# A change to a kernel

A Trainium2 kernel in Tile. Each change is traced through the code before it is run; then its result is given, and at the end why.

## The inputs

From the reference program:

~~~python
D_MODEL = 1024
BATCH = 1
SEQ = 256
DEPTH = 2
CHUNK = 64
MEM_LEN = 256
Q_BLOCK = 128
N_MIXERS = 2
DA_HEADS = 6
DA_HEAD_DIM = 64
DA_WIDTH = DA_HEADS * 2 * DA_HEAD_DIM
HG_HEADS = 6
HG_KEY_DIM = 128
HG_VAL_DIM = 128
HG_KEY_WIDTH = HG_HEADS * HG_KEY_DIM
HG_VAL_WIDTH = HG_HEADS * HG_VAL_DIM
MEM_HEADS = 4
MEM_HEAD_DIM = 64
MEM_WIDTH = MEM_HEADS * MEM_HEAD_DIM
MIX_WIDTH = DA_WIDTH + MEM_WIDTH
D_FF_DENSE = 2816
N_EXPERTS = 8
TOP_K = 2
D_FF_EXPERT = 3584
EPS = 1e-6
MASK_VALUE = -1e30
N_A = (DEPTH + 1) // 2
N_B = DEPTH // 2
F32 = jnp.float32
RET_HEADS = 4
RET_DK = 256
RET_DV = 512
RET_CHUNK = 128
MLA_HEADS = 8
MLA_NOPE = 128
MLA_ROPE = 64
MLA_V = 128
MLA_Q_RANK = 256
MLA_KV_RANK = 256
ATTN_Q_BLOCK = 128
MOBA_HEADS = 16
MOBA_DH = D_MODEL // MOBA_HEADS
MOBA_BLOCK = 256
MOBA_TOPK = 3
MOBA_Q_CHUNK = 32
ROPE_THETA = 10000.0
LN_EPS = 1e-5
RMS_EPS = 1e-6
NEG = -1e30
DN_ALPHA = (2.0 * DEPTH) ** 0.25
DN_BETA = (8.0 * DEPTH) ** -0.25
N_ODD = DEPTH // 2
def setup_inputs(seed=0):
    out = dict(first_inputs(seed))
    for name, value in second_inputs(seed + 1).items():
        if name != "x":
            out[name + "_2"] = value
    for name, value in third_inputs(seed + 2).items():
        if name != "x":
            out[name + "_3"] = value
    return out
def setup_inputs(seed=0):
    import zlib
    import numpy as np
    out = dict(_drawn_inputs(seed))
    spreads = {}
    factors = {'a_mem_norm': 8.0,
     'b_out_norm': 3.324,
     'b_mem_norm': 8.0,
     'q_norm_even_2': 8.0,
     'kv_norm_even_2': 8.0,
     'norm_post_3': 2.958,
     'mlstm_conv_b_3': 2.692}
    for name, (base, spread) in spreads.items():
        noise = np.random.default_rng([zlib.crc32(name.encode()), seed]).standard_normal(out[name].shape)
        drawn = base * np.exp(spread * noise) if base else spread * noise
        out[name] = __import__('jax').numpy.asarray(drawn.astype(out[name].dtype))
    for name, factor in factors.items():
        out[name] = (out[name] * factor).astype(out[name].dtype)
    return out
~~~

## The kernel

This version passes the check below. Parts that the changes do not touch are left out, as marked.

~~~python
import math
from contextlib import ExitStack
import numpy as np
import concourse.bass as bass
import concourse.tile as tile
from concourse import mybir
from concourse._compat import with_exitstack
F32 = mybir.dt.float32
FR = mybir.dt.float32r
BF = mybir.dt.bfloat16
I32 = mybir.dt.int32
U32 = mybir.dt.uint32
# ... lines 13 to 16 left out
MUL, ADD, SUB, MAX, MIN = ALU.mult, ALU.add, ALU.subtract, ALU.max, ALU.min
P = 128
S = 256
D = 1024
# ... lines 21 to 23 left out
def constants():
    i = np.arange(P)
    c = {}
    c["ident"] = f32(np.eye(P))
# ... lines 28 to 64 left out
class Kern:
    def __init__(self, ctx, tc, ins, cst, out):
# ... lines 67 to 69 left out
        self.V, self.A, self.G, self.T = nc.vector, nc.scalar, nc.gpsimd, nc.tensor
        self.n = 0
        mk = lambda name, bufs, **k: ctx.enter_context(tc.tile_pool(name=name, bufs=bufs, **k))
        self.cp = mk("cp", 1)
        self.xp = mk("xp", 1)
        self.wp = mk("wp", 1)
        self.kp = mk("kp", 1)
        self.sm = mk("sm", 4)
        self.tp = mk("tp", 1)
        self.ps = mk("ps", 1, space=bass.MemoryType.PSUM)
        self.NRAW, self.NHI, self.NLO, self.NK, self.NW = 3, 3, 3, 4, 5
        self.XM = 1
        self.x = self.xp.tile([P, 2, D], F32, name="x")
        self.added, self.turn = (None, 0), 0
        self.later, self.pace, self.spreading = [], 0, False
        self.setup()
    def spread(self, n):
        if not self.spreading:
            self.spreading = True
            for _ in range(min(n, len(self.later))):
                self.later.pop(0)()
            self.spreading = False
    def nm(self, s="t"):
        self.n += 1
        return f"{s}{self.n}"
    def small(self, n, dtype=F32, tag=None):
        return self.sm.tile([P, n], dtype, name=self.nm("s"), tag=tag or f"s{n}", bufs=6)
    def w2(self, shape=(P, 512), dtype=F32, tag="w2", bufs=None):
        return self.tp.tile(list(shape), dtype, name=self.nm("w"), tag=tag, bufs=bufs or self.NW)
    def bank(self, tag, shape=(P, 512), dtype=F32):
        return self.ps.tile(list(shape), dtype, name=self.nm("p"), tag="mm" if tag == "mm" else "q", bufs=4)
    def load(self, dst, src, eng=None):
        (eng or self.nc.sync).dma_start(dst, src)
    def const(self, name, pool=None, shape=None, dtype=F32):
        t = (pool or self.cp).tile(list(shape or self.c[name].shape), dtype, name=self.nm("c"))
        self.load(t, self.c[name])
        return t
    def bcast(self, src, n, pool, eng=None):
        t = pool.tile([P, n], F32, name=self.nm("b"))
        self.load(t, bass.AP(tensor=src.tensor, offset=src.offset, ap=[[0, P], [1, n]]), eng)
        return t
    def setup(self):
        self.ident = self.const("ident")
        self.gains = {}
        self.mem = self.load_mem()
    def load_mem(self):
        mem = self.big("kl", (P, 2, D))
        for m in range(2):
            self.load(mem[:, m], self.i["mem"][0, m * P:(m + 1) * P, :])
        return mem
    def columns(self, specs, pool=None):
# ... lines 121 to 130 left out
        for g in groups:
            tot = g[-1][3] + g[-1][2]
            r = self.w2((P, P))
            for key, ap, n, at in g:
                self.load(r[at:at + n, :], bass.AP(tensor=ap.tensor, offset=ap.offset, ap=[[P, n], [1, P]]))
            pt = self.bank("tp")
            self.T.transpose(pt[:, :tot], r[:tot, :], self.ident[:tot, :tot])
            t = pool.tile([P, tot], F32, name=self.nm("g"))
            self.V.tensor_copy(t, pt[:, :tot])
            for key, ap, n, at in g:
                self.gains[key] = t[:, at:at + n]
    def rsq(self, v, scale=1.0, eps=0.0, mk=None):
        V = self.V
        n = v.shape[1]
        h, y, t = (mk() if mk else self.small(n, tag=f"r{n}") for _ in range(3))
        V.tensor_scalar(y, v, float(scale), float(eps), op0=MUL, op1=ADD)
        V.tensor_scalar(h, y, -0.5, None, op0=MUL)
        V.tensor_scalar(y.bitcast(I32), y.bitcast(I32), 1, None, op0=ALU.arith_shift_right)
# ... lines 149 to 163 left out
    def ktile(self):
        a = self.kp.tile([P, 8, S], FR, name=self.nm("kh"), tag="kh", bufs=self.NK)
        b = self.kp.tile([P, 8, S], FR, name=self.nm("kl"), tag="kl", bufs=self.NK)
        return a, b
    def big(self, which, shape, dtype=F32):
        return self.kp.tile(list(shape), dtype, name=self.nm("big"), tag=which, bufs=self.NK)
    def to_k(self, src, nk, kt, k0=0, gain=None, bias=None, scale=1.0):
        hi, lo = kt
        step = 1 if gain is not None else 2
        for k in range(0, nk, step):
            kk = min(step, nk - k)
            pt = self.bank("tp")
            pv = pt.rearrange("p (k t) -> p k t", t=S)
            for j in range(kk):
                for m in range(2):
                    self.T.transpose(pv[:, j, m * P:(m + 1) * P], src[:, m, (k + j) * P:(k + j + 1) * P], self.ident)
            h, l = hi[:, k0 + k:k0 + k + kk], lo[:, k0 + k:k0 + k + kk]
            if bias is not None:
# ... lines 182 to 188 left out
            elif gain is not None:
# ... lines 190 to 192 left out
            elif scale != 1.0:
                self.A.activation(h, pv[:, :kk], AF.Copy, scale=scale)
                self.V.scalar_tensor_tensor(l, pv[:, :kk], scale, h.bitcast(F32), op0=MUL, op1=SUB)
            else:
                self.A.activation(h, pv[:, :kk], AF.Copy)
                self.V.tensor_tensor(l, pv[:, :kk], h.bitcast(F32), SUB)
    def slot(self):
        pool, n = self.added
        self.turn = (self.turn + 1) % (self.NRAW + n)
        if self.turn < n:
            return pool.tile([P, 2048], F32, name=self.nm("raw"), tag="raw", bufs=n)
        return self.wp.tile([P, 2048], F32, name=self.nm("raw"), tag="raw", bufs=self.NRAW)
    def plain(self, parts, nk, w):
        raw = self.slot()
        rv = raw[:, :nk * w].rearrange("p (k c) -> p k c", k=nk)
        at = 0
        for ap in parts:
            wi = ap.shape[1]
            self.load(rv[:, :, at:at + wi], ap.rearrange("(k p) c -> p k c", p=P))
            at += wi
        return raw
    def weights(self, parts, nk, w):
        n = nk * w
        raw = self.plain(parts, nk, w)[:, :n]
        hi = self.wp.tile([P, 2048], FR, name=self.nm("whi"), tag="whi", bufs=self.NHI)[:, :n]
        lo = self.wp.tile([P, 2048], FR, name=self.nm("wlo"), tag="wlo", bufs=self.NLO)[:, :n]
        self.A.activation(hi, raw, AF.Copy)
        self.V.tensor_tensor(lo, raw, hi.bitcast(F32), SUB)
        self.spread(self.pace)
        return hi.rearrange("p (k c) -> p k c", k=nk), lo.rearrange("p (k c) -> p k c", k=nk)
    def linear(self, kts, nkt, parts, w, ms=((0, P), (P, P)), bias=None, k_first=0):
        out = [self.bank("mm") for _ in ms]
        step = max(1, min(nkt, 2048 // w))
        if bias is not None:
            for o, (a, n) in zip(out, ms):
                self.T.matmul(o[:n, :w], self.ones2[:, :n], bias, start=True, stop=False)
        for k0 in range(0, nkt, step):
            nk = min(step, nkt - k0)
            wh, wl = self.weights([ap[k0 * P:(k0 + nk) * P, :] for ap in parts], nk, w)
            for o, (a, n) in zip(out, ms):
                for k in range(nk):
                    kh, kl = kts[(k0 + k) // 8]
                    kk = (k0 + k) % 8
                    first, last = k0 + k == 0 and bias is None, k0 + k == nkt - 1
                    self.T.matmul(o[:n, :w], kh[:, kk, a:a + n], wh[:, k], start=first, stop=False)
                    self.T.matmul(o[:n, :w], kh[:, kk, a:a + n], wl[:, k], start=False, stop=False)
                    self.T.matmul(o[:n, :w], kl[:, kk, a:a + n], wh[:, k], start=False, stop=last)
        return out
    def linear_fm(self, kt, ap):
        wh, wl = self.weights([ap], 8, S)
        o = self.bank("mm", (P, 2, S))
        for b in range(2):
            sl = slice(b * P, (b + 1) * P)
            for k in range(8):
                self.T.matmul(o[:, b], wh[:, k, sl], kt[0][:, k], start=(k == 0), stop=False)
                self.T.matmul(o[:, b], wh[:, k, sl], kt[1][:, k], start=False, stop=False)
                self.T.matmul(o[:, b], wl[:, k, sl], kt[0][:, k], start=False, stop=(k == 7))
        return o
    def split_bias(self):
        b = self.w2((120, 124))
        hi = self.w2((120, 124), FR, tag="w1", bufs=2)
        self.load(b, self.i["b_in_3"][0].rearrange("(r c) -> r c", r=120))
        self.V.tensor_copy(hi, b)
        self.V.tensor_tensor(b, b, hi.bitcast(F32), SUB)
        dp = self.ctx.enter_context(self.tc.tile_pool(name="dp", bufs=1, space=bass.MemoryType.DRAM))
        self.brow = dp.tile([2, 14880], F32, name="brow")
        self.load(self.brow[0].rearrange("(r c) -> r c", r=120), hi.bitcast(F32))
        self.load(self.brow[1].rearrange("(r c) -> r c", r=120), b)
    def bias_rows(self, cols):
        r = self.p3.tile([2, 512], FR, name=self.nm("br"), tag="br", bufs=2)
        at = 0
        for c, w in cols:
            self.load(r[:, at:at + w].bitcast(F32), self.brow[:, c:c + w])
            at += w
        return r[:, :at]
    def residual(self, kts, nkt, W):
        for n in range(2):
            o = self.linear(kts, nkt, [W[:, n * 512:(n + 1) * 512]], 512)
            for m in range(2):
                xs = self.x[:, m, n * 512:(n + 1) * 512]
                self.V.tensor_tensor(xs, xs, o[m], ADD)
    def softmax_rows(self, s, G, p, sums):
        nb = self.small(G)
        self.V.tensor_reduce(nb, s, AX.X, MAX, negate=True)
        for g in range(G):
            self.A.activation(p[:, g], s[:, g], AF.Exp, bias=nb[:, g:g + 1], accum_out=sums[:, g:g + 1])
    def causal(self, m, heads, po, dv, sums):
        nk = P * (m + 1)
        G = 512 // nk
        T = self.T
        for h0 in range(0, len(heads), G):
            hs = heads[h0:h0 + G]
            n = len(hs)
            s = self.bank("at", (P, G, nk))
            for j, (qk, _) in enumerate(hs):
                for i, (q, k) in enumerate(qk):
                    T.matmul(s[:, j], q[:, m * P:(m + 1) * P], k[:, :nk], start=(i == 0), stop=False)
                T.matmul(s[:, j, m * P:], self.identb, self.causal_b, start=False, stop=True)
            p = self.w2((P, G, nk))
            self.softmax_rows(s[:, :n], n, p, sums[:, h0:h0 + n])
# ... lines 293 to 296 left out
    def mem_attention(self, kT, v, qT, cat, at):
        for m in range(2):
            o = self.bank("at")
            rr = self.small(4)
            for j in range(2):
                s = self.bank("at", (P, 2, S))
                sl = slice(64 * j, 64 * j + 64)
                for b in range(2):
                    self.T.matmul(s[:, b], qT[sl, b, m * P:(m + 1) * P], kT[sl, b, :], start=True, stop=True)
                p = self.w2((P, 2, S))
                sums = self.small(2)
                self.softmax_rows(s, 2, p, sums)
                self.V.reciprocal(rr[:, j:4:2], sums)
# ... lines 310 to 318 left out
    def transposed(self, blocks, eng=None, bufs=None, tag="w2"):
        pt = self.bank("tp", (P, 4, P))
        for j, b in enumerate(blocks):
            self.T.transpose(pt[:, j], b, self.ident)
# ... lines 323 to 329 left out
    def mem_side(self, pool, gain, W):
        mem = self.mem or self.load_mem()
        self.mem = None
        r = self.rsq(self.sumsq(mem, D), 1.0 / D, 1e-6)
        mk = self.ktile()
        self.to_k(mem, 8, mk, gain=self.gains[gain])
# ... lines 336 to 344 left out
    def fm(self, src, nb, dst, scale=None, offs=None):
        offs = offs or [b * P for b in range(nb)]
        for b0 in range(0, nb, 2):
# ... lines 348 to 350 left out
            for b in range(n):
                for m in range(2):
                    self.T.transpose(pv[:, b, m * P:(m + 1) * P], src[:, m, offs[b0 + b]:offs[b0 + b] + P], self.ident)
            if scale is None:
# ... lines 355 to 357 left out
    def block1_mix_a(self):
        I, V, A, T, tc = self.i, self.V, self.A, self.T, self.tc
        with tc.tile_pool(name=self.nm("pa"), bufs=1) as pool:
            W = I["a_w_in"][0]
            self.added = (pool, 1)
            kT_m, v_m = self.mem_side(pool, "a_mem_norm", I["a_w_mem_kv"][0])
            for m in range(2):
                self.load(self.x[:, m], I["x"][0, m * P:(m + 1) * P, :])
            dist = self.const("dist", pool)
            lv = pool.tile([P, 4, 64], F32, name="lamv")
            for j, n in enumerate(("a_lam_q1", "a_lam_k1", "a_lam_q2", "a_lam_k2")):
                ap = I[n]
                self.load(lv[:, j], bass.AP(tensor=ap.tensor, offset=ap.offset, ap=[[0, P], [1, 64]]))
# ... lines 371 to 380 left out
            xk = self.ktile()
            self.to_k(self.x, 8, xk, gain=self.gains["a_norm_mix"])
            rstd = self.rsq(self.sumsq(self.x, D), 1.0 / D, 1e-6)
            ck = self.ktile()
            rq = self.small(2)
            V.tensor_scalar(rq, rstd, 0.125, None, op0=MUL)
            o = self.linear([xk], 8, [W[:, 2304:2560]], 256)
# ... lines 388 to 395 left out
            for g in range(3):
# ... lines 397 to 400 left out
                for j in range(3):
                    c0 = 768 * j + S * g
                    o = self.linear([xk], 8, [W[:, c0:c0 + S]], S)
                    t = v if j == 2 else qk[j]
                    for m in range(2):
                        A.activation(t[:, m], o[m][:, :S], AF.Copy, scale=(rq if j == 0 else rstd)[:, m:m + 1])
# ... lines 407 to 409 left out
                for m in range(2):
                    nk = P * (m + 1)
                    sb = self.big("kh" if m == 0 else "kl", (P, 2, 2, S))
                    for j in range(2):
                        s = self.bank("at", (P, 2, S))
                        sl = slice(64 * j, 64 * j + 64)
                        for h in range(2):
                            T.matmul(s[:, h, :nk], qT[sl, h, m * P:(m + 1) * P], kT[sl, h, :nk], start=True, stop=True)
                        for h in range(2):
                            slope = 2.0 ** (-8.0 * (2 * g + h + 1) / 6)
                            V.scalar_tensor_tensor(sb[:, h, j, :nk], dist[:, m, :nk], -slope, s[:, h, :nk],
# ... lines 421 to 423 left out
                    nb, sums = self.small(4), self.small(4)
                    for h in range(2):
                        V.tensor_reduce(nb[:, 2 * h:2 * h + 2], sb[:, h, :, :nk], AX.X, MAX, negate=True)
                        for j in range(2):
                            A.activation(sb[:, h, j, :nk], sb[:, h, j, :nk], AF.Exp, bias=nb[:, 2 * h + j:2 * h + j + 1],
                                         accum_out=sums[:, 2 * h + j:2 * h + j + 1])
                    r = self.small(4)
                    V.reciprocal(r, sums)
                    V.tensor_copy(r0, r[:, 0:4:2])
                    aa = self.w2((P, 2, S))
                    for h in range(2):
                        cf = self.small(1)
                        V.scalar_tensor_tensor(cf, sums[:, 2 * h:2 * h + 1], neglam, r[:, 2 * h + 1:2 * h + 2],
                                               op0=MUL, op1=MUL)
                        V.scalar_tensor_tensor(aa[:, h, :nk], sb[:, h, 1, :nk], cf, sb[:, h, 0, :nk], op0=MUL, op1=ADD)
# ... lines 439 to 445 left out
            self.residual([ck], 8, I["a_w_out"][0])
            self.added = (None, 0)
    def head_rms(self, po, H, r0, gain, dst, gate=None):
        V, A = self.V, self.A
# ... lines 450 to 453 left out
        if r0 is not None:
# ... lines 455 to 457 left out
        if r0 is not None:
            V.tensor_tensor(f, f, r0, MUL)
        for h in range(H):
            V.scalar_tensor_tensor(dst[:, h * P:(h + 1) * P], po[:, h * P:(h + 1) * P], f[:, h:h + 1],
                                   gain if gate is None else gate[:, h * P:(h + 1) * P], op0=MUL, op1=MUL)
    def block1_dense(self):
        I, V, A = self.i, self.V, self.A
        W, Wd = I["dense_w_gate_up"][0], I["dense_w_down"][0]
        F = 2816
        xk = self.ktile()
# ... lines 468 to 475 stand in the diff
        while f < F:
            w = min(512, F - f)
            nb = w // P
            go = self.linear(kts, 8, [W[:, f:f + w]], w, ms)
            uo = self.linear(kts, 8, [W[:, F + f:F + f + w]], w, ms)
            for m, (a, n) in enumerate(ms):
                sg = self.w2((P, 512))
                sc = 1.0 if rstd is None else rstd[:n, m:m + 1]
                A.activation(sg[:n, :w], go[m][:n, :w], AF.Silu, scale=sc)
                V.scalar_tensor_tensor(sg[:n, :w], uo[m][:n, :w], sc, sg[:n, :w], op0=MUL, op1=MUL)
                pt = self.bank("tp", (P, 4, P))
                for b in range(nb):
                    T.transpose(pt[:, b, :n], sg[:n, b * P:(b + 1) * P], self.ident[:n, :n])
                k0 = f // P
                b = 0
                while b < nb:
                    kt, kk = hk[(k0 + b) // 8], (k0 + b) % 8
                    e = min(nb - b, 8 - kk)
                    h, l = kt[0][:, kk:kk + e, a:a + n], kt[1][:, kk:kk + e, a:a + n]
                    A.activation(h, pt[:, b:b + e, :n], AF.Copy)
                    V.tensor_tensor(l, pt[:, b:b + e, :n], h.bitcast(F32), SUB)
                    b += e
            f += w
    def block1_mix_b(self):
        I, V, A, T, G, tc = self.i, self.V, self.A, self.T, self.G, self.tc
        with tc.tile_pool(name=self.nm("pb"), bufs=1) as pool:
            W = I["b_w_in"][0]
            stage = self.big("kh", (P, 2, 8, P))
            self.load(stage, self.c["levels"])
            levels = self.big("kl", (P, 2, 8, P), FR)
            V.tensor_copy(levels, stage)
            stage = self.big("kh", (P, 7 * 64 + P))
            self.load(stage, self.c["levsel"])
# ... lines 509 to 513 left out
            xk = self.ktile()
            self.to_k(self.x, 8, xk, gain=self.gains["b_norm_mix"])
            rstd = self.rsq(self.sumsq(self.x, D), 1.0 / D, 1e-6)
            rq = self.small(2)
            V.tensor_scalar(rq, rstd, 0.125, None, op0=MUL)
            ck = self.ktile()
            fz = self.big("kh", (P, 2, 768))
            kk = self.big("kl", (P, 2, 768))
            for n in range(2):
                o = self.linear([xk], 8, [W[:, 768 + 384 * n:768 + 384 * (n + 1)]], 384)
                for m in range(2):
                    sl = slice(384 * n, 384 * (n + 1))
                    z, k = fz[:, m, sl], kk[:, m, sl]
                    A.activation(z, o[m][:, :384], AF.Copy, scale=rstd[:, m:m + 1])
                    A.activation(k, z, AF.Abs)
                    A.activation(k, k, AF.Exp, scale=-1.0)
            o = self.linear([xk], 8, [W[:, 3072:3328]], S)
# ... lines 531 to 533 left out
            ln = self.big("kh", (P, 2, 768))
# ... lines 535 to 538 left out
            fh = self.big("kh", (P, 2, 768), FR)
# ... lines 540 to 547 left out
            for g in range(3):
# ... lines 549 to 552 left out
                o = self.linear([xk], 8, [W[:, c0:c0 + S], W[:, 1536 + c0:1536 + c0 + S]], 512)
                for m in range(2):
                    A.activation(q[:, m], o[m][:, :S], AF.Copy, scale=rstd[:, m:m + 1])
                    A.activation(v[:, m], o[m][:, S:], AF.Copy, scale=rstd[:, m:m + 1])
                o = self.linear([xk], 8, [W[:, 2304 + c0:2304 + c0 + S]], S)
                for m in range(2):
                    A.activation(gt[:, m], o[m][:, :S], AF.Copy, scale=rstd[:, m:m + 1])
# ... lines 560 to 570 left out
                for h in range(2):
                    at = pool.tile([P, 3, P], F32, name=self.nm("at"), tag="at", bufs=2)
                    ats.append(at)
                    V.memset(at, 0.0)
                    fs = slice(c0 + h * P, c0 + (h + 1) * P)
                    for half in range(2):
                        e = pool.tile([P, 2, 4, P], F32, name=self.nm("e"), tag="e", bufs=2)
                        for m in range(2):
                            d = self.bank("at", (P, 4, P))
                            for f in (fh, fl):
                                T.matmul(d, f[:, m, fs], levels[:, m, 4 * half:4 * half + 4], start=f is fh, stop=f is fl)
# ... lines 582 to 602 left out
                    for m in range(2):
                        ts = slice(m * P, (m + 1) * P)
# ... lines 605 to 609 left out
                for h, at in enumerate(ats):
                    hs = slice(h * P, (h + 1) * P)
# ... lines 612 to 617 left out
            self.residual([ck], 8, I["b_w_out"][0])
    def moe(self):
        I, V, A, T, G, tc = self.i, self.V, self.A, self.T, self.G, self.tc
        E, F = 8, 3584
        with tc.tile_pool(name=self.nm("pe"), bufs=1) as pool:
# ... lines 623 to 625 left out
            self.load(rt, I["moe_router"][0].rearrange("(k p) e -> p k e", p=P))
            gr = self.big("kl", (P, D))
            self.load(gr, bass.AP(tensor=I["moe_norm"].tensor, offset=I["moe_norm"].offset, ap=[[0, P], [1, D]]))
            gain = self.gains["moe_norm"]
            V.tensor_tensor(rt, rt, gain.unsqueeze(2).to_broadcast([P, 8, E]), MUL)
            lp = [self.bank("mm") for _ in range(2)]
            for k in range(0, 8, 2):
                pt = self.bank("tp", (P, 2, S))
                for j in range(2):
                    for m in range(2):
                        T.transpose(pt[:, j, m * P:(m + 1) * P], self.x[:, m, (k + j) * P:(k + j + 1) * P], self.ident)
# ... lines 637 to 641 left out
            rstd = self.rsq(self.sumsq(self.x, D), 1.0 / D, 1e-6)
            sel = pool.tile([P, 2, E], F32, name="sel")
            cmb = pool.tile([P, 2, E], F32, name="cmb")
            for m in range(2):
                lg, mx, fx = self.small(E), self.small(8), self.small(8)
                ix = self.small(8, U32, tag="ix")
                V.tensor_scalar(lg, lp[m][:, :E], rstd[:, m:m + 1], None, op0=MUL)
# ... lines 649 to 674 left out
            V.tensor_copy(mi, most)
            t = self.big("kh", (P, 2, D))
            th, tl = (pool.tile([P, 2, D], FR, name=self.nm("t")) for _ in range(2))
            for m in range(2):
                V.scalar_tensor_tensor(t[:, m], self.x[:, m], rstd[:, m:m + 1], gr, op0=MUL, op1=MUL)
                A.activation(th[:, m], t[:, m], AF.Copy)
# ... lines 681 to 691 stand in the diff
        pool, th, tl, sel, cmb, rk, iota = self.moe_state
        def places():
            g = pool.tile([P, 2, 2, P], FR, name=self.nm("g"), tag="g", bufs=2)
            for m in range(2):
                for j in range(2):
                    V.tensor_scalar(g[:, m, j], iota[:, base:base + P], rk[:, m, e + j:e + j + 1], sel[:, m, e + j:e + j + 1],
# ... lines 698 to 708 left out
        def back(j):
            gf = out["g"].bitcast(F32)
            pt = self.bank("tp", (P, 4, P))
            for m in range(2):
                T.transpose(pt[:, m], gf[:, m, j], self.ident)
# ... lines 714 to 722 left out
    def expert_slots(self, base):
        I, V, A, T, G = self.i, self.V, self.A, self.T, self.G
        E, F = 8, 3584
        got = {}
        for f in self.gather(0, base, got):
            f()
        for e in range(E):
            j = e % 2
            if j == 0:
                cur, got = got, {}
            elif e < E - 1:
                self.later += self.gather(e + 1, base, got)
            self.pace = 1
            W, Wd = I["moe_w_gate_up"][0, e], I["moe_w_down"][0, e]
            xk = tuple(t[:, :, j * P:(j + 1) * P] for t in cur["x"])
            gT, w = cur["back", j]
            hk = [self.ktile() for _ in range(2)]
            halves = [(a[:, :, s:s + P], b[:, :, s:s + P]) for a, b in hk for s in (0, P)]
            self.swiglu([xk], W, F, None, halves, ((0, P),))
            for n in range(2):
                o = self.linear(halves, F // P, [Wd[:, n * 512:(n + 1) * 512]], 512, ((0, P),))[0]
                yh, yl = self.w2(dtype=FR), self.w2(dtype=FR)
                A.activation(yh, o, AF.Copy, scale=w)
                V.scalar_tensor_tensor(yl, o, w, yh.bitcast(F32), op0=MUL, op1=SUB)
                def scatter(m, n=n, yh=yh, yl=yl, gT=gT):
                    o = self.bank("tp")
                    T.matmul(o, gT[:, m], yh, start=True, stop=False)
                    T.matmul(o, gT[:, m], yl, start=False, stop=True)
                    xs = self.x[:, m, n * 512:(n + 1) * 512]
                    V.tensor_tensor(xs, xs, o, ADD)
                self.later += [lambda m=m, f=scatter: f(m) for m in range(2)]
            if e == E - 1:
                self.spread(len(self.later))
        self.pace = 0
    def angles(self):
        I, V, A = self.i, self.V, self.A
        self.cos = self.bp.tile([P, 2, 160], F32, name="cos")
        self.sin = self.bp.tile([P, 2, 160], F32, name="sin")
        inv = self.w2((P, 160))
        c = self.c["inv"]
        self.load(inv, bass.AP(tensor=c.tensor, offset=c.offset, ap=[[0, P], [1, 160]]))
        pi = self.small(2, I32, tag="posi")
        self.load(pi, I["positions_2"][0].rearrange("(m p) -> p m", p=P))
# ... lines 766 to 770 left out
        big = 12582912.0
# ... lines 772 to 775 left out
        V.tensor_scalar(k, a, 1.0 / two_pi, big, op0=MUL, op1=ADD)
        V.tensor_scalar(k, k, -big, None, op0=ADD)
# ... lines 778 to 786 left out
        V, G = self.V, self.G
# ... lines 788 to 797 left out
        self.A.activation(dst, o, AF.Copy, scale=scale)
        th = self.w2((P, n))
        self.A.activation(th, dst, AF.Tanh, scale=0.5)
        self.V.scalar_tensor_tensor(dst, th, 1.0, dst, op0=ADD, op1=MUL)
    def block2_even(self):
        I, V, A, T, G, tc = self.i, self.V, self.A, self.T, self.G, self.tc
        W = I["w_in_even_2"][0]
        fn = self.big("kl", (P, D))
        self.load(fn, bass.AP(tensor=I["final_norm"].tensor, offset=I["final_norm"].offset, ap=[[0, P], [1, D]]))
        with tc.tile_pool(name=self.nm("pv"), bufs=1) as pool:
            f4 = lambda *sh: pool.tile([P, *sh], F32, name=self.nm("f"), tag="f4", bufs=6)
            f2 = lambda *sh: pool.tile([P, *sh], F32, name=self.nm("f"), tag="f2", bufs=4)
            xk = self.ktile()
            self.to_k(self.x, 8, xk, gain=self.gains["final_norm"])
            rstd = pool.tile([P, 2], F32, name="rstd")
            V.tensor_copy(rstd, self.rsq(self.sumsq(self.x, D), 1.0 / D, 1e-6))
            for m in range(2):
                V.scalar_tensor_tensor(self.x[:, m], self.x[:, m], rstd[:, m:m + 1], fn, op0=MUL, op1=MUL)
            lat = f4(2, 512)
            o = self.linear([xk], 8, [W[:, 6144:6656]], 512)
            for m in range(2):
                A.activation(lat[:, m], o[m], AF.Copy, scale=rstd[:, m:m + 1])
            mg = self.big("kh", (P, 2, D))
# ... lines 821 to 823 left out
            for w in (384, 352, 352):
                o = self.linear([xk], 8, [W[:, at:at + w]], w)
                for m in range(2):
                    c = 64 if at == 6656 else 0
                    if c:
                        A.activation(kpe[:, m, 64:], o[m][:, :64], AF.Copy, scale=rstd[:, m:m + 1])
                    g0 = at + c - 6720
                    self.gate(o[m][:, c:w], mg[:, m, g0:g0 + w - c], rstd[:, m:m + 1])
# ... lines 832 to 841 left out
            self.to_k(lat, 2, lk, 0, gain=self.gains["q_norm"])
            self.to_k(lat[:, :, S:], 2, lk, 2, gain=self.gains["kv_norm"])
# ... lines 844 to 852 left out
            for hf in range(2):
# ... lines 854 to 859 left out
                kv = self.big("kl", (P, 2, D))
# ... lines 861 to 876 left out
                for m in range(2):
# ... lines 878 to 880 left out
                    sums, r = self.small(4), self.small(4)
                    self.causal(m, heads, po, P, sums)
                    V.reciprocal(r, sums)
                    V.tensor_scalar(r, r, 0.5, None, op0=MUL)
                    for h in range(4):
                        hs = slice(h * P, (h + 1) * P)
# ... lines 887 to 890 left out
            self.load(dec, self.c["decay"])
            rk = self.small(2, tag="rk")
            V.tensor_scalar(rk, rstd, 1.0 / 16, None, op0=MUL)
            ckr = [self.ktile() for _ in range(2)]
            for h in range(4):
                qk, v, gt = f4(2, 2, S), f4(2, 512), f4(2, 512)
                o = self.linear([xk], 8, [W[:, S * h:S * (h + 1)], W[:, 1024 + S * h:1024 + S * (h + 1)]], 512)
                for m in range(2):
                    A.activation(qk[:, m, 0], o[m][:, :S], AF.Copy, scale=rstd[:, m:m + 1])
# ... lines 900 to 911 left out
                o = self.linear([xk], 8, [W[:, 2048 + 512 * h:2048 + 512 * (h + 1)]], 512)
                for m in range(2):
                    A.activation(v[:, m], o[m], AF.Copy, scale=rstd[:, m:m + 1])
                o = self.linear([xk], 8, [W[:, 4096 + 512 * h:4096 + 512 * (h + 1)]], 512)
                for m in range(2):
                    self.gate(o[m], gt[:, m], rstd[:, m:m + 1])
# ... lines 918 to 926 left out
                for m in range(2):
# ... lines 928 to 935 left out
                    V.bn_aggr(mv, st)
                    f = self.rsq(mv[:, 1:2], 1.0, 1e-5)
                    nb = self.small(1)
                    V.tensor_scalar(f, f, 0.5, None, op0=MUL)
                    V.scalar_tensor_tensor(nb, mv[:, 0:1], -1.0, f, op0=MUL, op1=MUL)
                    A.activation(cat[:, m], po, AF.Identity, scale=f, bias=nb)
                    G.tensor_tensor(cat[:, m], cat[:, m], gt[:, m], MUL)
                self.to_k(cat, 4, ckr[h // 2], 4 * (h % 2))
            self.deep_residual([ckr[0], ckr[1], ckc], 24, I["w_out_even_2"][0])
        return self.post_norm(0)
    def deep_residual(self, kts, nkt, W):
        alpha = 4.0 ** 0.25
        for n in range(2):
            o = self.linear(kts, nkt, [W[:, n * 512:(n + 1) * 512]], 512)
            for m in range(2):
                xs = self.x[:, m, n * 512:(n + 1) * 512]
                self.V.scalar_tensor_tensor(xs, xs, alpha, o[m], op0=MUL, op1=ADD)
    def post_norm(self, i, split=True):
        I, V = self.i, self.V
        gb = self.big("kl", (P, 2, D))
        for j, n in enumerate(("ln_g_2", "ln_b_2")):
            ap = I[n][i]
            self.load(gb[:, j], bass.AP(tensor=ap.tensor, offset=ap.offset, ap=[[0, P], [1, D]]))
        for m in range(2):
            xm = self.x[:, m]
            st, mv = self.small(12), self.small(2)
            for j in range(2):
                V.bn_stats(st[:, 6 * j:6 * j + 6], xm[:, 512 * j:512 * (j + 1)])
            V.bn_aggr(mv, st)
            f = self.rsq(mv[:, 1:2], 1.0, 1e-5)
            V.scalar_tensor_tensor(xm, xm, mv[:, 0:1], gb[:, 0], op0=SUB, op1=MUL)
            V.scalar_tensor_tensor(xm, xm, f, gb[:, 1], op0=MUL, op1=ADD)
        if split:
            xk = self.ktile()
            self.to_k(self.x, 8, xk)
            return xk
    def block2_odd(self, xk):
        I, V, A, T, G, tc = self.i, self.V, self.A, self.T, self.G, self.tc
        W = I["w_in_odd_2"][0]
        with tc.tile_pool(name=self.nm("po"), bufs=1) as pool:
# ... lines 976 to 982 left out
            for g in range(2):
                rot = []
                for j in range(2):
                    t, r = f4(2, 512), f4(2, 512)
                    c0 = 1024 * j + 512 * g
                    o = self.linear([xk], 8, [W[:, c0:c0 + 512]], 512)
# ... lines 989 to 997 left out
                for b0 in range(0, 4, 2):
                    pt = self.bank("tp", (P, 2, S))
                    for b in range(2):
                        for m in range(2):
                            T.transpose(pt[:, b, m * P:(m + 1) * P], rot[0][:, m, (b0 + b) * P:(b0 + b + 1) * P], self.ident)
# ... lines 1003 to 1006 left out
                o = self.linear([xk], 8, [W[:, c0:c0 + 512]], 512)
                for m in range(2):
                    A.activation(v[:, m], o[m], AF.Copy)
                o = self.linear([xk], 8, [W[:, c0 + 1024:c0 + 1536]], 512)
# ... lines 1011 to 1013 left out
                for m in range(2):
# ... lines 1015 to 1017 left out
                    sums, r = self.small(8), self.small(8)
                    self.causal(m, heads, po, 64, sums)
                    V.reciprocal(r, sums)
                    V.tensor_scalar(r, r, 0.5, None, op0=MUL)
                    V.tensor_tensor(cat[:, m].rearrange("p (h e) -> p h e", h=8), po.rearrange("p (h e) -> p h e", h=8),
                                    r.unsqueeze(2).to_broadcast([P, 8, 64]), MUL)
                    G.tensor_tensor(cat[:, m], cat[:, m], gt[:, m], MUL)
                self.to_k(cat, 4, ck, 4 * g)
            self.deep_residual([ck], 8, I["w_out_odd_2"][0])
        return self.post_norm(1, split=False)
    def early(self):
        I = self.i
        self.identb = self.cp.tile([P, P], BF, name="identb")
        self.V.tensor_copy(self.identb, self.ident)
        cz = self.w2((P, P))
        self.load(cz, self.c["causal"])
        self.causal_b = self.cp.tile([P, P], BF, name="causalb")
        self.V.tensor_copy(self.causal_b, cz)
        self.ones2 = self.cp.tile([2, P], FR, name="ones2")
        self.V.memset(self.ones2.bitcast(F32), 1.0)
        b = I["b_in_3"][0]
        W = I["mlstm_conv_w_3"][0]
        dw = I["conf_dw_w_3"][0]
        specs = [(n, I[n], 8) for n in ("b_norm_mix", "b_mem_norm", "dense_norm", "moe_norm", "final_norm")]
        specs += [("q_norm", I["q_norm_even_2"], 2), ("kv_norm", I["kv_norm_even_2"], 2),
                  ("c", I["c_3"], 8), ("b_ada", I["b_ada_3"], 24), ("norm_pre", I["norm_pre_3"], 8),
                  ("norm_post", I["norm_post_3"], 8), ("pe", I["nsa_cmp_pe_3"], 64),
                  ("b_a", b[0:2048], 16), ("b_b", b[5128:8200], 24), ("b_c", b[8200:9736], 12),
                  ("b_cks", b[9736:9992], 2), ("b_ckw", b[10248:10504], 2), ("cw_b", I["mlstm_conv_b_3"], 16),
                  ("cw", W, 64), ("dw_b", I["conf_dw_b_3"], 8), ("cln_g", I["conf_ln_g_3"], 8),
                  ("cln_b", I["conf_ln_b_3"], 8), ("dw0", dw[0:16], 128), ("dw1", dw[16:31], 120)]
# ... lines 1049 to 1072 stand in the diff
        bias = self.bias_rows(cols)
        return self.linear([self.hk], 8, [I["w_in_3"][0][:, a:a + n] for a, n in cols], sum(n for _, n in cols), bias=bias)
    def branch(self, i, yk, mk=None):
        I, V, A, G = self.i, self.V, self.A, self.G
        for n in range(2):
            sl = slice(n * 512, (n + 1) * 512)
            o = self.tm(11808 + 1024 * i + 512 * n, 512)
# ... lines 1080 to 1082 left out
            o = self.linear([yk], 8, [I["w_branch_3"][0, i][:, sl]], 512)
            for m in range(2):
                if i == 0:
                    V.scalar_tensor_tensor(self.merged[:, m, sl], th[m], 1.0, o[m], op0=ADD, op1=MUL)
                else:
                    V.scalar_tensor_tensor(th[m], th[m], 1.0, o[m], op0=ADD, op1=MUL)
                    (V if mk else G).tensor_tensor(self.merged[:, m, sl], self.merged[:, m, sl], th[m], ADD)
            if mk:
                self.to_k(self.merged[:, :, sl], 4, mk, 4 * n, scale=0.5)
    def block3(self):
        I, V, A, T, tc = self.i, self.V, self.A, self.T, self.tc
        xn = self.big("kh", (P, 2, D))
        for m in range(2):
            ss = self.small(1)
            A.activation(xn[:, m], self.x[:, m], AF.Square, accum_out=ss)
            rstd = self.rsq(ss, 1.0 / D, 1e-6)
            A.activation(xn[:, m], self.x[:, m], AF.Copy, scale=rstd)
        self.hk = self.ktile()
        self.to_k(xn, 8, self.hk, gain=self.ada[:, 8:16], bias=self.ada[:, 0:8])
        with tc.tile_pool(name=self.nm("p3"), bufs=1) as self.p3:
            u = self.conformer_in()
            self.pace = 6
            yk = self.mlstm()
            self.merged = self.big("kl", (P, 2, D))
            self.branch(0, yk)
            state = self.nsa_in()
            self.pace = 0
            self.spread(len(self.later))
            yk2 = self.nsa(*state)
            self.pace = 1
            yk = self.conformer_out(u)
            self.pace = 2
            self.branch(1, yk)
            self.pace = 0
            self.spread(len(self.later))
            gnp = self.big("kh", (P, D))
            for n in range(2):
                b = self.w2((P, 4, P))
                A.activation(b, self.ada[:, 16 + 4 * n:20 + 4 * n].unsqueeze(2).to_broadcast([P, 4, P]), AF.Copy)
                pt = self.bank("tp", (P, 4, P))
                for j in range(4):
                    T.transpose(pt[:, j], b[:, j], self.ident)
# ... lines 1125 to 1135 left out
            for m in range(2):
                s1 = self.small(1)
                V.tensor_tensor(s1, ss[:, 2 * m:2 * m + 1], ss[:, 2 * m + 1:2 * m + 2], ADD)
                f = self.rsq(s1, 1.0 / D, 1e-6)
                t = self.big("kl", (P, D))
                for n in range(2):
                    sl = slice(n * 512, (n + 1) * 512)
                    V.scalar_tensor_tensor(t[:, sl], outs[n][m], f, gnp[:, sl], op0=MUL, op1=MUL)
                    V.tensor_tensor(t[:, sl], t[:, sl], self.x[:, m, sl], ADD)
                    self.load(self.out[0, m * P:(m + 1) * P, sl], t[:, sl])
    def mlstm(self):
        I, V, A, T, G, pool = self.i, self.V, self.A, self.T, self.G, self.p3
# ... lines 1148 to 1150 left out
        self.load(tri, self.c["tri"])
# ... lines 1152 to 1157 left out
        cw, cb = self.gains["cw"], self.gains["cw_b"]
        self.mlstm_weights(self.tm(5120, 8), tri, wt, em)
        for h in range(4):
# ... lines 1161 to 1163 left out
            self.load(nq, bass.AP(tensor=ap.tensor, offset=ap.offset, ap=[[0, P], [1, S]]))
# ... lines 1165 to 1177 left out
            for j in range(2):
                o = self.linear_fm(self.hk, I["w_in_3"][0][:, 1024 * j + S * h:1024 * j + S * (h + 1)])
                for b in range(2):
                    kb = 8 * j + 2 * h + b
                    A.activation(ci[:, 2 * j + b, 3:], o[:, b], AF.Identity, bias=self.gains["b_a"][:, kb:kb + 1])
# ... lines 1183 to 1192 left out
            for m in range(2):
                nk = P * (m + 1)
                s = self.bank("at")
                for b in range(2):
                    T.matmul(s[:, :nk], u[:, b, m * P:(m + 1) * P], u[:, 2 + b, :nk], start=(b == 0), stop=(b == 1))
# ... lines 1198 to 1223 left out
        V, A, T, pool = self.V, self.A, self.T, self.p3
# ... lines 1225 to 1229 left out
        A.activation(t, t, AF.Exp, scale=-1.0)
        A.activation(t, t, AF.Ln, bias=1.0)
        V.scalar_tensor_tensor(lf, lf, 0.0, t, op0=MIN, op1=SUB)
# ... lines 1233 to 1260 left out
        A.activation(em, em, AF.Exp, scale=-1.0)
# ... lines 1262 to 1265 left out
    def conformer_in(self):
        I, V, A, G, pool = self.i, self.V, self.A, self.G, self.p3
        W = I["w_in_3"][0]
# ... lines 1269 to 1293 left out
    def conformer_out(self, u):
        I, V, A, T = self.i, self.V, self.A, self.T
        W = I["w_in_3"][0]
# ... lines 1297 to 1332 left out
    def nsa_in(self):
        I, V, A, T, G, pool = self.i, self.V, self.A, self.T, self.G, self.p3
        W = I["w_in_3"][0]
# ... lines 1336 to 1390 left out
        qT = self.big("kh", (P, 8, S))
        for g in range(4):
            o = self.linear_fm(self.hk, W[:, 8200 + S * g:8200 + S * (g + 1)])
# ... lines 1394 to 1397 left out
        for c0, n in ((9736, "b_cks"), (10248, "b_ckw")):
            o = self.linear_fm(self.hk, W[:, c0:c0 + S])
            k = f2(2, S)
            for g in range(2):
                A.activation(k[:, g], o[:, g], AF.Identity, bias=self.gains[n][:, g:g + 1])
# ... lines 1403 to 1413 left out
    def nsa(self, kcmp, vcmp, qT, ks, v, ga):
        I, V, A, T, G, pool = self.i, self.V, self.A, self.T, self.G, self.p3
# ... lines 1416 to 1418 left out
        self.load(cmask, self.c["cmask"])
        yk = []
        def compressed(g, m, hc):
# ... lines 1422 to 1428 left out
            nb, sums, r = self.small(4), self.small(4), self.small(4)
# ... lines 1430 to 1433 left out
            V.tensor_reduce(sums, p, AX.X, ADD)
            V.tensor_scalar(r, sums, 1e-30, None, op0=MAX)
# ... lines 1436 to 1438 left out
            for h in range(4):
                T.transpose(pt[:16, h], p[:, h], self.ident)
# ... lines 1441 to 1447 left out
        def full(g, m, hc, w):
# ... lines 1449 to 1452 left out
            sums, r = self.small(4), self.small(4)
            self.causal(m, heads, po, P, sums)
            V.reciprocal(r, sums)
            V.tensor_tensor(r, r, gsl[:, :, 1 + w], MUL)
            for h in range(4):
                hs = slice(h * P, (h + 1) * P)
# ... lines 1459 to 1465 left out
        for g in range(2):
# ... lines 1467 to 1474 left out
            self.later.append(first)
            for m in range(2):
                self.later.append(lambda g=g, m=m, at=at: compressed(g, m, at["hc"]))
                for w in range(2):
                    self.later.append(lambda g=g, m=m, w=w, at=at: full(g, m, at["hc"], w))
            self.later.append(lambda g=g, at=at: gated(g, at["hc"], at["z"]))
        return yk
    def start(self):
        I = self.i
        self.columns([("a_mem_norm", I["a_mem_norm"], 8), ("a_norm_mix", I["a_norm_mix"], 8)])
    def finish(self):
        self.load(self.out[0].rearrange("(m p) d -> p m d", p=P), self.x)
    def run(self, phases=None):
        do = lambda p: phases is None or p in phases
        tc = self.tc
        self.start()
        with tc.tile_pool(name="bp", bufs=1) as self.bp:
            if do("a"):
                self.block1_mix_a()
            else:
                for m in range(2):
                    self.load(self.x[:, m], self.i["x"][0, m * P:(m + 1) * P, :])
            self.early()
            if do("d"):
                self.block1_dense()
            if do("b"):
# ... lines 1501 to 1508 stand in the diff
            if do("o"):
                if xk is None:
                    xk = self.ktile()
                    self.to_k(self.x, 8, xk)
                self.block2_odd(xk)
            if do("3"):
                self.block3()
        if not do("3"):
            self.finish()
_INS = ['x', 'mem', 'a_norm_mix', 'a_w_in', 'a_lam_q1', 'a_lam_k1', 'a_lam_q2', 'a_lam_k2', 'a_subln', 'a_mem_norm',
        'a_w_mem_kv', 'a_w_out', 'b_norm_mix', 'b_w_in', 'b_lb_logits', 'b_out_norm', 'b_mem_norm', 'b_w_mem_kv',
        'b_w_out', 'dense_norm', 'dense_w_gate_up', 'dense_w_down', 'moe_norm', 'moe_router', 'moe_w_gate_up',
        'moe_w_down', 'final_norm', 'positions_2', 'w_in_even_2', 'q_norm_even_2', 'w_uq_even_2',
        'kv_norm_even_2', 'w_ukv_even_2', 'w_out_even_2', 'w_in_odd_2', 'w_out_odd_2', 'ln_g_2', 'ln_b_2', 'c_3',
        'w_ada_3', 'b_ada_3', 'norm_pre_3', 'norm_post_3', 'w_in_3', 'b_in_3', 'mlstm_conv_w_3', 'mlstm_conv_b_3',
# ... lines 1524 to 1528 left out
def kernel(**inputs):
# ... lines 1530 to 1538 left out
    out = nc.dram_tensor("out_0_dram", (1, S, D), F32, kind="ExternalOutput").ap()
# ... lines 1540 to 1543 left out
~~~

## The check

Each version is built for the chip and then run in the instruction-level simulator with its race detector on. The run must end, and the outputs must be finite and agree with the reference within bounds. A version can fail by a data race, a semaphore race, a deadlock, NaN or inf, wrong values, a read of memory that it has not written, or a refusal by the build. The simulator fills memory that was never written with NaN and refuses most reads of bytes that still belong to an earlier tile. Tile gives a tile its slot at its first write; tiles of one tag take their slots in the order in which the code first writes them, while other ready work may be reordered; a deadlock over slots is found when the kernel is built.

## Change 1, to the kernel above

~~~diff
--- before.py
+++ after.py
@@ -468,8 +468,12 @@
         self.to_k(self.x, 8, xk, gain=self.gains["dense_norm"])
         rstd = self.rsq(self.sumsq(self.x, D), 1.0 / D, 1e-6)
         hk = [self.ktile() for _ in range(3)]
-        self.swiglu([xk], W, F, rstd, hk, ((0, P), (P, P)))
-        self.residual(hk, F // P, Wd)
+        with self.tc.tile_pool(name=self.nm("pd"), bufs=1) as pool:
+            self.later, self.pace = self.adaptive(pool), 1
+            self.swiglu([xk], W, F, rstd, hk, ((0, P), (P, P)))
+            self.residual(hk, F // P, Wd)
+            self.spread(len(self.later))
+            self.pace = 0
     def swiglu(self, kts, W, F, rstd, hk, ms):
         V, A, T = self.V, self.A, self.T
         f = 0
@@ -681,11 +685,10 @@
                 V.tensor_tensor(tl[:, m], t[:, m], th[:, m].bitcast(F32), SUB)
             self.moe_state = (pool, th, tl, sel, cmb, rk, iota)
             self.added = (pool, self.XM)
-            self.adaptive()
             n = self.nc.values_load(mi[0:1, 0:1], min_val=0, max_val=S)
+            self.expert_slots(0)
             with tc.If(n > P):
                 self.expert_slots(P)
-            self.expert_slots(0)
             self.added = (None, 0)
     def gather(self, e, base, out):
         V, A, T = self.V, self.A, self.T
@@ -1049,24 +1052,36 @@
         self.columns(specs, self.bp)
         self.angles()
         self.split_bias()
-    def adaptive(self):
-        I, V, A, T = self.i, self.V, self.A, self.T
+    def adaptive(self, pool):
+        I, V, T = self.i, self.V, self.T
         c = self.gains["c"]
         self.ada = self.bp.tile([P, 24], F32, name="ada")
-        for n in range(6):
-            o = self.bank("mm")
-            for k0 in (0, 4):
-                w = self.plain([I["w_ada_3"][0][k0 * P:(k0 + 4) * P, n * 512:(n + 1) * 512]], 4, 512)
-                for k in range(4):
-                    T.matmul(o[:1], c[:, k0 + k:k0 + k + 1], w[:, k * 512:(k + 1) * 512], start=(k0 + k == 0), stop=(k0 + k == 7))
-            r = self.w2()
-            A.activation(r[:1], o[:1], AF.Copy)
+        one = self.bp.tile([P, 1], F32, name="one")
+        V.memset(one, 1.0)
+        sums = {}
+        def add(n, k):
+            w = pool.tile([P, 2, D], F32, name=self.nm("wa"), tag="wa", bufs=2)
+            self.load(w, I["w_ada_3"][0][k * P:(k + 2) * P, n * D:(n + 1) * D].rearrange("(k p) c -> p k c", p=P))
+            if k == 0:
+                sums[n] = pool.tile([P, D], F32, name=self.nm("sa"), tag="sa", bufs=2)
+                V.tensor_scalar(sums[n], w[:, 0], c[:, 0:1], None, op0=MUL)
+            for j in range(2):
+                if k + j:
+                    V.scalar_tensor_tensor(sums[n], w[:, j], c[:, k + j:k + j + 1], sums[n], op0=MUL, op1=ADD)
+        def total(n):
             pt = self.bank("tp")
-            for j in range(4):
-                T.transpose(pt[:, j:j + 1], r[:1, j * P:(j + 1) * P], self.ident[:1, :1])
-            V.tensor_tensor(self.ada[:, 4 * n:4 * n + 4], pt[:, :4], self.gains["b_ada"][:, 4 * n:4 * n + 4], ADD)
-        V.scalar_tensor_tensor(self.ada[:, 8:16], self.ada[:, 8:16], 1.0, self.gains["norm_pre"], op0=ADD, op1=MUL)
-        V.tensor_tensor(self.ada[:, 16:24], self.ada[:, 16:24], self.gains["norm_post"], MUL)
+            for j in range(8):
+                T.matmul(pt[:, j:j + 1], sums[n][:, j * P:(j + 1) * P], one, start=True, stop=True)
+            ad = self.ada[:, 8 * n:8 * n + 8]
+            V.tensor_tensor(ad, pt[:, :8], self.gains["b_ada"][:, 8 * n:8 * n + 8], ADD)
+            if n == 1:
+                V.scalar_tensor_tensor(ad, ad, 1.0, self.gains["norm_pre"], op0=ADD, op1=MUL)
+            elif n == 2:
+                V.tensor_tensor(ad, ad, self.gains["norm_post"], MUL)
+        out = []
+        for n in range(3):
+            out += [lambda n=n, k=k: add(n, k) for k in range(0, 8, 2)] + [lambda n=n: total(n)]
+        return out
     def tm(self, c0, w, more=()):
         I = self.i
         cols = [(c0, w), *more]
@@ -1501,8 +1516,10 @@
                 self.block1_mix_b()
             if do("m"):
                 self.moe()
-            elif do("3"):
-                self.adaptive()
+            if do("3") and not do("d"):
+                with tc.tile_pool(name="pd", bufs=1) as pool:
+                    for f in self.adaptive(pool):
+                        f()
             xk = None
             if do("e"):
                 xk = self.block2_even()
~~~

### Trace

1. The diff, hunk by hunk.
   - `block1_dense`: opens a pool `pd`, sets `self.later` to the `adaptive` closures with `pace` 1 around `swiglu` and `residual`, drains the list, then sets `pace` to 0.
   - `moe`: drops `self.adaptive()`. `expert_slots(0)` now comes before `tc.If(n > P)` with `expert_slots(P)`.
   - `adaptive(pool)`: the tags are `wa` (2 × [P,2,1024] F32) and `sa` (2 × [P,1024] F32). New `bp` tiles are `ada` and `one`. It uses PSUM tag `q` through `bank("tp")`, and no longer uses `mm`, `w2` or raw slots.
   - `run`: a fallback taken when phase "d" is absent.

2. Do the inputs of `adaptive` exist at the new time? In `run`, `self.early()` stands before `self.block1_dense()`, and `early` calls `self.columns(specs, self.bp)`. Its specs hold "c" (8), "b_ada" (24), "norm_pre" (8) and "norm_post" (8), and `columns` writes `self.gains[key]`. Those tiles are in `bp`, which stays open throughout `run`. `one` is filled by `V.memset(one, 1.0)`, traced before any closure. The fallback in `run` is skipped when `phases` is None, because `do("d")` is then true. This closes.

3. When do the closures run, and do all of them run inside `pd`? There are three groups of four adds and one total, 15 closures. `weights` calls `self.spread(self.pace)` once per call.
   - In `swiglu`, F = 2816 gives five chunks of w = 512 and one of 256. At w = 512, `step` is 4, so each linear makes two `weights` calls; at 256, `step` is 8 and there is one.
   - The calls total 5 × 2 × 2 + 2 = 22, so the list is empty after call 15, in the fourth chunk.
   - `residual` finds nothing left, and `self.spread(len(self.later))` is a no-op before the pool closes.
   - The lambdas bind `n=n, k=k`, and no closure calls `weights`, so nothing recurses.

4. The sum by hand, n = 0.
   - k = 0: `w` takes rows 0..255 and columns 0..1023 as [P,2,D], so `w[p,j]` is row 128j + p. `V.tensor_scalar(sums[n], w[:, 0], c[:, 0:1], None, op0=MUL)` writes all 1024 columns. The loop skips j = 0 because `k + j` is 0; j = 1 adds row block 1 with `c[:, 1:2]`.
   - k = 2 adds blocks 2 and 3; k = 6 adds 6 and 7. Each of the eight blocks counts once.
   - The last group, n = 2, reads columns 2048..3071. The old code reached 6 × 512 = 3072, so that is in bounds.
   - `sums[n]` is both output and `in1` over exactly the same bytes, element for element, in F32. `scalar_tensor_tensor` has two tensor inputs, both starting at partition 0, so the different-quadrant hang does not arise.

5. Does `total` give the same layout as the transposes did? `T.matmul(pt[:, j:j + 1], sums[n][:, j * P:(j + 1) * P], one, ...)` computes lhsT.T @ rhs: output partition q gets the sum over p of `sums[p, 128j + q]`. That is ada feature 1024n + 128j + q, stored in column 8n + j. Previously feature 512n' + 128j' went to column 4n' + j', the same flat column. `b_ada` columns 8n..8n+7 match. n = 1 gives 8:16 with `norm_pre` and the 1.0; n = 2 gives 16:24 with `norm_post`, as before. The operands are F32 with contraction 128, output [128,1] in PSUM, one stationary block of 128 columns: legal shapes.

6. Eight matmuls with `start=True` share one bank. Does a later start destroy an earlier column? The Trainium skill, on the PSUM page, says `first_mm` clears written bits over the bank and quadrants and leaves data alone. Each column is one complete matmul and none accumulates afterwards, so columns 0..7 all keep their data. `pt[:, :8]` reads exactly those, with one PSUM tensor input. Tile's dependencies order the VectorE read after the writes. No collision follows.

7. Slots. Could `wa`, `sa` or `q` lock up?
   - `wa`: 12 tiles over 2 slots. Load number 3 waits for the VectorE reads of tile 1, which need only its DMA, `c` and `sums[0]`.
   - `sa`: `sums[2]` is the third tile and reuses the slot of `sums[0]`, last read by `total(0)`, traced five closures earlier. Nothing reads `sums[0]` later.
   - `q`: `total` takes a bank inside `weights`, while `linear` holds `mm` banks. At that moment `swiglu` holds no pending `q` tile, since its `pt` comes after both linears and is read without any `weights` call between.
   - `mm`: `go` and `uo` take two each, four of four, and `adaptive` adds none.
   - `kh`/`kl`: `xk` plus three `hk` fill all four, and `adaptive` takes none.
   Every wait points to earlier traced work, so no cycle exists.

8. Does `pd` fit? It takes 2 × 8192 + 2 × 4096 = 24576 bytes per partition. In `block2_even`, pool `pv` has `f4` with 6 buffers of up to (2,512) F32, 6 × 4096 = 24576 bytes, plus `rstd` and the `f2` tiles. It stands on the same permanent pools with `ada` already in `bp`. So `pd` needs less than a pool that already fits. `one` adds one F32 column to `bp`; that growth is small.

9. The moved `If`. Does `expert_slots(P)` depend on having run first?
   - It gathers from `th` and `tl`, both written before `values_load`, and not from `self.x`. The scatters only add into `self.x`, so order changes rounding alone.
   - State between calls: at `e == E - 1`, `self.spread(len(self.later))` empties the list and `self.pace = 0` follows. The body therefore begins with nothing left over from outside, and ends the same way.
   - At the start of `moe` the list is also empty, by step 3.
   - `n` is loaded before `expert_slots(0)`; that function's printed lines do not write `mi` or `n`.
   - Part of `gather` is left out, but its text is unchanged and its state is `self.moe_state`, set before both calls.

10. Does skipping the `If` leave a tile unwritten? Tiles made in `expert_slots(P)` are held in its locals (`got`, `cur`, `hk`) and are not read afterwards. `block2_even` reads `self.x`, which `expert_slots(0)` always updates. Semaphores across the conditional block are generated by Tile, which schedules it as one unit; work followed the `If` before as well. Nothing in `pe` outlives the pool, because the closures were drained.

11. Does removing the old raw traffic disturb `slot()`? `plain` was called 12 times, and `NRAW + n` is 4, so `turn` shifts by 0 modulo 4. The residue only selects a pool anyway. `self.ada` is read only in `block3`, long after `total(2)`. That closes.

12. Weighing. No fault was found. The riskiest new access is `total`'s eight starts in one bank followed by `pt[:, :8]`; it is closed by single-matmul groups with `start=True, stop=True` on disjoint columns. Next is the drain of closures before `pd` closes, settled by 22 `weights` calls for 15 closures. The remaining doubt lies in the reordered conditional block and omitted lines. The forecast is that the version passes.

Verdict before the run: it passes the check (chance of passing: 90 in 100).

### Result

The version passed the check.

## Why change 1 passed

A near version deadlocked:

~~~text
DeadlockException: Deadlock detected!
Tile raw888_4973 (needed by I-4884, BassTileConditionalBlock from kernel.py::689) is waiting for a slot of tag 'raw' of pool 'wp' (bufs=3); only 2 of that tag's slots are held (by raw861_4864, raw863_4868), but this control-flow block can't start until as many are free as its body uses.
If the tiles on a line above must be live at the same time, raise bufs= for their tag or give some of them another tag.
  line 1556, in kernel: with tile.TileContext(nc) as tc:
~~~

From that version to this one (the hunks that bear on the fault; 9 others are left out):

~~~diff
--- before.py
+++ after.py
@@ -214,5 +214,5 @@
     def weights(self, parts, nk, w):
         n = nk * w
-        raw = (self.ahead.pop(0) if self.ahead else self.plain(parts, nk, w))[:, :n]
+        raw = self.plain(parts, nk, w)[:, :n]
         hi = self.wp.tile([P, 2048], FR, name=self.nm("whi"), tag="whi", bufs=self.NHI)[:, :n]
         lo = self.wp.tile([P, 2048], FR, name=self.nm("wlo"), tag="wlo", bufs=self.NLO)[:, :n]
@@ -682,13 +686,8 @@
             self.moe_state = (pool, th, tl, sel, cmb, rk, iota)
             self.added = (pool, self.XM)
-            self.adaptive((0, 1, 2), lambda: None)
-            W = I["moe_w_gate_up"][0, 0]
-            self.ahead = [self.plain([W[k * P:(k + 4) * P, c:c + 512]], 4, 512) for c, k in ((0, 0), (0, 4), (F, 0))]
             n = self.nc.values_load(mi[0:1, 0:1], min_val=0, max_val=S)
-            kept, self.ahead = self.ahead, []
+            self.expert_slots(0)
             with tc.If(n > P):
                 self.expert_slots(P)
-            self.ahead = kept
-            self.expert_slots(0)
             self.added = (None, 0)
     def gather(self, e, base, out):
~~~

The riskiest place is the entry to `tc.If(n > P)`. The message states the rule: the block "can't start until as many are free as its body uses", counted per tag. So no `raw` tile of `wp` that the body's count needs may be held across the `If` for a later reader.

The near version broke this. It filled `self.ahead` with three `self.plain(...)` tiles, set them aside in `kept`, traced the `If` with `self.expert_slots(P)`, and only then gave them to `self.expert_slots(0)`. The message shows two of the three `wp` slots held, by `raw861_4864` and `raw863_4868`. The third preload likely went to the added pool through `slot()`. The body's `raw888_4973` needed slots whose holders had readers only behind the block, so the wait was circular.

In the passing version `weights` takes `raw = self.plain(parts, nk, w)[:, :n]` and reads it at once with `A.activation(hi, raw, AF.Copy)` and the subtraction. `self.expert_slots(0)` stands before the `If`, so every `raw` tile traced earlier has its last reader earlier too. The parent kernel had the `If` first and was safe for the same reason: nothing was preloaded across it. The `adaptive` loads use tag `wa` in `pd`, which is closed before `moe`.

On a chip. No chip run of this version is shown, and a pass in the simulator leaves that open.

The trace in hindsight. The forecast was right. Steps 9 and 10 looked at the `If` and found that no pending closure passes over it; step 12 kept the reordered block as a remaining doubt. They never asked whether the body's `raw` slots were free at entry; step 7 counted `wa`, `sa`, `q`, `mm` and `kh`/`kl` but not `raw`.

Step 7 is false in "traced five closures earlier": `total(0)` is the 5th closure and `add(2, 0)` the 11th, six apart. The wait still points backwards. Step 1 is false in calling `ada` a new `bp` tile: the old `adaptive` already made it there, as step 8 says, and only `one` is new.

The 22 `weights` calls, 15 closures, 24576 bytes and 12 old `plain` calls recount correctly. Step 9 leaned on the left-out part of `gather`; the pass settles that doubt and the moved `If` for the build and, in the simulator, for the paths that this run took.

To carry over. When a change moves or preloads tiles around a Tile `If`, list each tag the body uses and check that no slot it needs is held by a tile whose last reader is traced after the block.
